# A change to a kernel

A Trainium2 kernel in raw Bass. Each change is traced through the code before it is run; then its result is given, and at the end why.

## The inputs

From the reference program:

~~~python
D_MODEL = 1024
BATCH = 1
SEQ = 256
DEPTH = 1
HEAD_DIM = 64
BRANCH_W = D_MODEL // 4
N_BRANCH = 4
N_HEADS = BRANCH_W // HEAD_DIM
SC_K = 3
SB_BLOCK = 128
SSM_GROUPS = 2
SSM_STATE = 64
SSM_CONV_K = 4
SSM_CHUNK = 256
SSM_CONV_DIM = BRANCH_W + 2 * SSM_GROUPS * SSM_STATE
MOBA_BLOCK = 256
MOBA_TOPK = 3
MOBA_QCHUNK = 128
SEQ_MULTIPLE = 256
FFN_HIDDEN = ((8 * D_MODEL + 3 * 256 - 1) // (3 * 256)) * 256
RMS_EPS = 1e-6
W_A_IN = 3 * BRANCH_W
W_B_IN = 3 * BRANCH_W
W_C_IN = BRANCH_W + SSM_CONV_DIM + N_HEADS
W_D_IN = 3 * BRANCH_W
W_G_IN = N_BRANCH * D_MODEL
IN_SPLITS = [W_A_IN, W_A_IN + W_B_IN, W_A_IN + W_B_IN + W_C_IN,
             W_A_IN + W_B_IN + W_C_IN + W_D_IN]
N_IN = W_A_IN + W_B_IN + W_C_IN + W_D_IN + W_G_IN
DEPTH_2 = 2
N_MIXERS = 2
RET_HEADS = 4
RET_QK_DIM = D_MODEL // RET_HEADS
RET_V_DIM = 2 * RET_QK_DIM
RET_QK_WIDTH = RET_HEADS * RET_QK_DIM
RET_V_WIDTH = RET_HEADS * RET_V_DIM
RET_IN_WIDTH = 2 * RET_QK_WIDTH + 2 * RET_V_WIDTH
def setup_inputs(seed=0):
    out = dict(first_inputs(seed))
    for name, value in second_inputs(seed + 1).items():
        if name != "x":
            out[name + "_2"] = value
    return out
def setup_inputs(seed=0):
    import zlib
    import numpy as np
    out = dict(_drawn_inputs(seed))
    spreads = {}
    factors = {}
    for name, (base, spread) in spreads.items():
        noise = np.random.default_rng([zlib.crc32(name.encode()), seed]).standard_normal(out[name].shape)
        drawn = base * np.exp(spread * noise) if base else spread * noise
        out[name] = __import__('jax').numpy.asarray(drawn.astype(out[name].dtype))
    for name, factor in factors.items():
        out[name] = (out[name] * factor).astype(out[name].dtype)
    return out
~~~

## The kernel

This version passes the check below. Parts that the changes do not touch are left out, as marked.

~~~python
from contextlib import ExitStack
import numpy as np
import concourse.bass as bass
from concourse import mybir
F32 = mybir.dt.float32
F32R = mybir.dt.float32r
BF16 = mybir.dt.bfloat16
I32 = mybir.dt.int32
ACT = mybir.ActivationFunctionType
ALU = mybir.AluOpType
AX = mybir.AxisListType
P = 128
S = 256
TT = S // P
D = 1024
KD = D // P
NH = 4
HD = 64
BW = 256
FF = 2816
NE = 8
FE = 3584
# ... lines 23 to 31 left out
PARAMS = {}
# ... lines 33 to 71 left out
FF_PAIRS = FF // (2 * P)
FF_ROWS = FF // (2 * P)
TILES = FE // (4 * P)
HC = FE // P
# ... lines 76 to 79 left out
RET = FF1 + 2 * FF_PAIRS + FF_ROWS
# ... lines 81 to 99 left out
class Order:
    def __init__(self, engine, sem):
        self.engine, self.sem, self.n = engine, sem, 0
    def done(self, instruction):
        instruction.then_inc(self.sem, 1)
        self.n += 1
        return self.n
    def wait(self, n=None):
        self.engine.wait_ge(self.sem, self.n if n is None else n)
class Kernel:
    def __init__(self, nc, ctx):
        self.nc, self.ctx = nc, ctx
        self.at = 16512
        self.sem = Signals(nc, ctx)
# ... lines 114 to 119 left out
    def place(self, name, shape, dtype=F32, at=None):
        size = int(np.prod(shape[1:])) * mybir.dt.size(dtype)
        if at is None:
            at = self.at
            self.at += -(-size // 32) * 32
        return self.nc.alloc_sbuf_tensor_at(name, shape, dtype, offset=at)
    def region(self, size):
        at = self.at
        self.at += size
        return at
    def allocate(self):
        place = self.place
        self.raw = place("raw", [P, NRAW, SLAB])
# ... lines 133 to 138 stand in the diff
        self.consts = place("consts", [P, NCONST])
        self.stage = place("stage", [P, NSTAGE])
        self.small = place("small", [P, 96])
        self.zero = place("zero", [P, P], BF16)
        self.eps = place("eps", [P, 1])
        self.junk = place("junk", [P, 1])
        self.root = place("root", [P, TT])
        self.ra = ra = self.region(24 * 2 * S * 4)
# ... lines 147 to 152 left out
        self.ps = self.ctx.enter_context(self.nc.psum_tensor("ps", [P, 8, 512], F32))
        self.rstd = self.ps[:, 7, S:2 * S]
        self.x_rows = place("x_rows", [P, TT, D], at=ra)
        self.out_rows = place("out_rows", [P, TT, D], at=ra)
        self.u = place("u", [P, 24, S], at=ra)
        self.y_hi = place("y_hi", [P, KD, S], F32R, at=rb)
        self.y_lo = place("y_lo", [P, KD, S], F32R, at=rb + KD * S * 4)
        self.zb = place("sb_scores", [P, NSTAGE], at=ra + 24576)
        self.sb = place("sb_softplus", [P, NSTAGE], at=ra + 24576 + 6144)
        self.zd = place("moba_scores", [P, NSTAGE], at=ra + 24576 + 12288)
        self.pd = place("moba_turned", [P, NSTAGE], at=ra + 24576 + 18432)
# ... lines 164 to 168 left out
        self.tri = place("ssm_steps", [P, NSTAGE], at=ra + 18 * 1024)
# ... lines 170 to 174 left out
        self.merged = place("merged", [P, KD, S], at=ra + 6144)
        self.m_hi = place("m_hi", [P, KD, S], F32R, at=ra + 24576)
        self.m_lo = place("m_lo", [P, KD, S], F32R, at=ra + 24576 + 8192)
        self.ff_hi = place("ff_hi", [P, FF // P, S], F32R, at=ra)
        self.ff_lo = place("ff_lo", [P, FF // P, S], F32R, at=ra + FF // P * S * 4)
        self.ff_silu = place("ff_silu", [P, 3, 2 * S], at=rb)
        self.ff_act = place("ff_act", [P, 3, 2 * S], at=rb + 6144)
        self.ret_q = place("ret_q", [P, KD, S], at=ra)
        self.ret_k = place("ret_k", [P, KD, S], at=ra + 8192)
        self.ret_v = place("ret_v", [P, TT, 2 * D], at=ra + 16384)
        self.ret_g = place("ret_g", [P, 2 * KD, S], at=ra + 32768)
# ... lines 186 to 188 left out
        self.ret_y_hi = place("ret_y_hi", [P, 2 * KD, S], F32R, at=ra)
        self.ret_y_lo = place("ret_y_lo", [P, 2 * KD, S], F32R, at=rb)
        self.ret_normed = place("ret_normed", [P, TT, 2 * BW], at=rd)
        self.fft = place("fft_features", [P, KD, 2 * S], at=ra)
        self.fft_hi = place("fft_hi", [P, KD, S], F32R, at=rb)
        self.fft_lo = place("fft_lo", [P, KD, S], F32R, at=rb + KD * S * 4)
        self.rows_hi = place("rows_hi", [P, TT, D], F32R, at=rb)
        self.rows_lo = place("rows_lo", [P, TT, D], F32R, at=rb + TT * D * 4)
        at = ra + 32768
        self.routing = {}
        for n in ("logit", "score", "first", "rest", "second", "gate", "chosen"):
            self.routing[n] = place("route_" + n, [P, TT, NE], at=at)
            at += TT * NE * 4
        self.gates = place("gates_of", [P, TT, NE + 1], at=at)
        self.places = place("place_of", [P, TT, NE + 1], at=at + 96)
        self.total = place("chosen_total", [P, NE + 1], at=at + 192)
# ... lines 205 to 220 stand in the diff
        at, _ = PARAMS[name]
        return self.params[:, at + i:at + i + n]
    def const(self, name, n=None):
        at, width = CONSTS[name]
        return self.consts[:, at:at + (n or width)]
    def slots(self, slot0):
        at = CONSTS["slot"][0] + slot0
# ... lines 228 to 234 left out
def flat(a):
    return a[:, :, :].rearrange("p k s -> p (k s)")
# ... lines 237 to 246 left out
def banks(k, first, n=3):
    return k.ps[:, first:first + n, :].rearrange("p b n -> p (b n)")
# ... lines 249 to 252 left out
def expert_slabs(gate_w, up_w, down_w):
# ... lines 254 to 257 left out
    for e in range(NE):
        hidden = lambda w, f: [w[:, e * KD + 4 * half:e * KD + 4 * half + 4, f * 4 * P:(f + 1) * 4 * P] for half in range(2)]
        back = lambda f: [down[:, e * HC + f * 4 + 2 * j:e * HC + f * 4 + 2 * j + 2, :] for j in range(2)]
# ... lines 261 to 291 left out
def sync_loads(k, sync, x, lasting):
    sync.dma_start(k.consts[:, :], lasting).then_inc(k.sem["consts_landed"], 16)
    rows = x.rearrange("a (t p) d -> p (a t) d", p=P)
    for half in range(2):
        c = slice(half * D // 2, (half + 1) * D // 2)
        sync.dma_start(k.x_rows[:, :, c], rows[:, :, c]).then_inc(k.sem[f"x_landed{half}"], 16)
# ... lines 298 to 304 left out
    sem = k.sem
# ... lines 306 to 320 left out
    pe.matmul(out, w_hi, x_hi, start=start, stop=False, **kw)
    pe.matmul(out, w_hi, x_lo, start=False, stop=False, **kw)
    return pe.matmul(out, w_lo, x_hi, start=False, stop=stop, **kw)
def clear_banks(k, pe, which):
    for b in which:
        pe.matmul(k.ps[:, b, :].rearrange("p (a n) -> p a n", n=P), k.zero[:, :],
                  k.zero[:, :].unsqueeze(1).to_broadcast([P, 4, P]), start=True, stop=True)
def tensor_features(k, pe, bank):
    hi, lo = tensor_slab(k, pe)
    hi, lo = (a.rearrange("p (k n) -> p k n", k=KD) for a in (hi, lo))
# ... lines 331 to 335 left out
    mm.then_inc(k.sem["slab_used"], 1)
def tensor_first_features(k, pe, bank, norm):
    hi, lo = tensor_slab(k, pe)
    hi, lo = (a.rearrange("p (k n) -> p k n", k=KD) for a in (hi, lo))
# ... lines 340 to 348 left out
    mm.then_inc(k.sem["slab_used"], 1)
def tensor_norm(k, pe, norm):
    sem, ps = k.sem, k.ps[:, 7, :]
# ... lines 352 to 355 left out
        mm = pe.matmul(ps[:, t:t + 1], k.sq[:, 0, t * P:(t + 1) * P], k.const("ones", 1), start=True, stop=True)
# ... lines 357 to 359 left out
        mm = pe.matmul(ps[:, S + t * P:S + (t + 1) * P], k.spread[:, t, :], k.const("ident"), start=True, stop=True)
    mm.then_inc(sem["rstd_spread"], 1)
def tensor_sum(k, pe, r, i, y_hi, y_lo, last):
    hi, lo = tensor_slab(k, pe)
    hi, lo = (a.rearrange("p (k n) -> p k n", k=2) for a in (hi, lo))
    pairs = [(c, f) for c in range(2) for f in range(KD)] if not last else \
        [(c, 2 * b + f) for b in range(4) for c in range(2) for f in range(2)]
    for c, f in pairs:
        mm = stationary_pair(pe, k.ps[:, SUM_BANK[r] + f // 2, f % 2 * S:(f % 2 + 1) * S],
                             hi[:, c, f * P:(f + 1) * P], lo[:, c, f * P:(f + 1) * P],
                             y_hi[:, 2 * i + c, :], y_lo[:, 2 * i + c, :], False, False, skip_group_check=True)
        if last and c == 1 and f % 2 and f < KD - 1:
            mm.then_inc(k.sem["sum_done"], 1)
    mm.then_inc(k.sem["slab_used"], 1)
def tensor_start(k, pe):
    sem, ps = k.sem, k.ps
# ... lines 376 to 410 left out
        mm = pe.matmul(out[:, P:S], values[:, 1, h * HD:(h + 1) * HD], tail(weights, h), start=False, stop=True)
# ... lines 412 to 420 left out
def tensor_branch(k, pe, place):
    hi, lo = tensor_slab(k, pe)
    hi, lo = (a.rearrange("p (k n) -> p k n", k=2) for a in (hi, lo))
# ... lines 424 to 432 left out
    mm.then_inc(k.sem["slab_used"], 1)
def tensor_mixers(k, pe):
    sem, ps, u, order = k.sem, k.ps, k.u, k.tensor_order
# ... lines 436 to 448 left out
        mm = pe.matmul(tail(banks(k, 0), h), key[:, P:S], q[:, P:S], start=True, stop=True)
# ... lines 450 to 459 left out
        mm = pe.matmul(wide(banks(k, 3), h), q[:, P:S], key, start=True, stop=True)
# ... lines 461 to 467 left out
        mm = pe.matmul(tail(banks(k, 0), h), k.const("suffix"), tail(k.sb, h), start=True, stop=True)
# ... lines 469 to 487 left out
        mm = pe.matmul(wide(banks(k, 0), h)[:, P:S], k.const("ones"), tail(k.tri, h), start=False, stop=True)
# ... lines 489 to 496 left out
        mm = pe.matmul(ps[:, 3 + g, S:W3], b[:, P:S], c[:, P:S], start=True, stop=True)
# ... lines 498 to 507 left out
        mm = pe.matmul(ps[:, 0, c * S:(c + 1) * S], k.const("ones"), u[:, 12 + c, :], start=True, stop=True)
# ... lines 509 to 529 left out
def tensor_feed_forward(k, pe, which):
    sem, norm, r = k.sem, (NORM2, FFN0)[which], (1, 3)[which]
    done = which * FF_PAIRS
# ... lines 533 to 548 left out
def tensor_retention(k, pe):
    sem, ps = k.sem, k.ps
    tensor_norm(k, pe, FINAL1)
    tensor_norm(k, pe, MIX0)
    for h in range(NH):
# ... lines 554 to 560 left out
        for c in range(2):
            if h:
                pe.wait_ge(sem["ret_copied"], 4 * (h - 1) + c + 1)
            hi, lo = tensor_slab(k, pe)
            hi, lo = (a.rearrange("p (k n) -> p k n", k=KD) for a in (hi, lo))
# ... lines 566 to 571 left out
            mm.then_inc(sem["slab_used"], 1)
# ... lines 573 to 614 left out
def tensor_fourier(k, pe):
    sem, ps = k.sem, k.ps
# ... lines 617 to 640 left out
    clear_banks(k, pe, range(4, 8))
# ... lines 642 to 644 left out
def tensor_route(k, pe):
    sem, ps = k.sem, k.ps
# ... lines 647 to 653 left out
    for t in range(TT):
        for half in range(2):
            for c in range(4):
                mm = pe.transpose(ps[:, 2 * t + half, c * P:(c + 1) * P], k.h32[:, 4 * half + c, t * P:(t + 1) * P], k.const("ident"))
            mm.then_inc(sem["rows_turned"], 1)
    chosen = k.routing["chosen"]
    pe.wait_ge(sem["chosen"], 1)
    pe.matmul(ps[:, 6, 0:NE], k.const("before"), chosen[:, 0, :], start=True, stop=True)
    pe.matmul(ps[:, 6, NE:2 * NE], k.const("ones"), chosen[:, 0, :], start=True, stop=False)
# ... lines 663 to 700 stand in the diff
def tensor_give_back(k, pe, e):
    for f in range(KD):
        out = k.ps[:, (2, 3, 6, 7)[f // 2], f % 2 * S:(f % 2 + 1) * S]
        pe.matmul(out, k.ye_hi[:, f * P:(f + 1) * P], k.pick_t[:, :], start=True, stop=False)
# ... lines 705 to 759 stand in the diff
    sem = k.sem
    tensor_norm(k, pe, FINAL2)
    pe.wait_ge(sem["x_scaled"], 2 * KD)
    for t in range(TT):
        for half in range(2):
            for c in range(4):
                mm = pe.transpose(k.ps[:, 2 * t + half, c * P:(c + 1) * P], k.xt[:, 4 * half + c, t * P:(t + 1) * P], k.const("ident"))
# ... lines 767 to 776 left out
def scalar_split(k, act, end=MOE + NE * PER_EXPERT):
    n = k.scalar_slab
    if n >= end:
        return
    act.wait_ge(k.raw_landed[n % NRAW], 16 * (n // NRAW + 1))
    if n >= NSPLIT:
        act.wait_ge(k.sem["slab_used"], n - NSPLIT + 1)
    act.activation(k.hi_slab(n), k.raw_slab(n), ACT.Copy).then_inc(k.sem["split_hi"], 1)
    k.scalar_slab += 1
def scalar_table(k, act, func):
    act.activation(k.junk[:, :], k.eps[:, :], func)
def scalar_square(k, act, b):
    c = slice(2 * b, 2 * b + 2)
    act.activation(k.sq[:, c, :], k.xt[:, c, :], ACT.Square).then_inc(k.sem["squared"], 1)
def scalar_root(k, act, norm):
    act.wait_ge(k.sem["norm_total"], norm + 1)
    act.activation(k.root[:, :], k.ps[:, 7, 0:TT], ACT.Sqrt, scale=1.0 / D, bias=k.eps[:, :]).then_inc(k.sem["root_ready"], 1)
def scalar_norm(k, act, norm):
# ... lines 795 to 797 left out
    for i in range(0, KD, 2):
        act.wait_ge(k.sem["h_whole"], KD * WHOLE[norm] + i + 2)
        act.activation(k.ht_hi[:, i:i + 2, :], k.h32[:, i:i + 2, :], ACT.Copy).then_inc(k.sem["h_hi"], 1)
# ... lines 801 to 807 left out
def scalar_start(k, act):
    sem = k.sem
# ... lines 810 to 817 left out
    for j in range(12):
        scalar_split(k, act)
        if j % 2 == 0:
            act.wait_ge(sem["slab_used"], PROJECT + j + 1)
            act.activation(k.u[:, 2 * j:2 * j + 2, :], pair(k.ps[:, j % NRAW, :]), ACT.Copy).then_inc(sem["u_copied_scalar"], 1)
    order, small = k.scalar_order, k.small
# ... lines 824 to 826 left out
    order.wait()
    last = order.done(act.activation(scratch, scratch, ACT.Exp, scale=-1.0))
    act.activation(rate, k.param("a_log", 0, 8), ACT.Exp)
    order.wait(last)
    act.activation(scratch, scratch, ACT.Ln, bias=1.0).then_inc(sem["steps_log"], 1)
def scalar_gate(k, act, n, raw=True):
    mix = [i for i, what in enumerate(GATES_BRANCHES) if what == "g"]
    act.wait_ge(k.sem["slab_used"], MIX + mix[n] + 1)
    act.activation(k.gate_slots[n], pair(k.ps[:, 6 + n % 2, :]), ACT.Copy if raw else ACT.Sigmoid).then_inc(k.sem["gate_out"], 1)
def scalar_y(k, act, branch, source):
    act.activation(k.y_hi[:, 2 * branch:2 * branch + 2, :], source, ACT.Copy).then_inc(k.sem["y_hi"], 1)
def scalar_mixers(k, act):
    sem, ps, u, order = k.sem, k.ps, k.u, k.scalar_order
    for bank, out in ((6, k.vb), (7, k.vd)):
        act.wait_ge(sem["values_turned"], bank - 5)
        act.activation(out[:, :, :], ps[:, bank, :].rearrange("p (t f) -> p t f", t=TT), ACT.Copy).then_inc(sem["values_copied"], 1)
# ... lines 843 to 846 left out
    order.wait()
    order.done(act.activation(k.sb[:, :], k.sb[:, :], ACT.Exp, scale=-1.0))
    order.wait()
# ... lines 850 to 866 left out
    act.activation(k.xbc_padded[:, :, 3:S + 3], u[:, 14:18, :], ACT.Copy).then_inc(sem["xbc_copied"], 1)
# ... lines 868 to 870 left out
    act.activation(k.pd[:, :], banks(k, 3), ACT.Copy).then_inc(sem["moba_copied"], 1)
# ... lines 872 to 922 left out
    def merged(q):
        act.wait_ge(sem["term_used"], 12 + q + 1)
        act.activation(k.m_hi[:, 2 * q:2 * q + 2, :], k.merged[:, 2 * q:2 * q + 2, :], ACT.Copy).then_inc(sem["merged_hi"], 1)
# ... lines 926 to 932 left out
def scalar_feed_forward(k, act, which):
    sem, norm, r = k.sem, (NORM2, FFN0)[which], (1, 3)[which]
    done, slab = which * FF_PAIRS, (FF1, FF2)[which]
    scalar_norm(k, act, norm)
    scalar_split(k, act)
    for j in range(FF_PAIRS):
# ... lines 939 to 942 left out
        act.wait_ge(sem["slab_used"], slab + 2 * j + 1)
# ... lines 944 to 946 left out
        act.activation(k.ff_hi[:, 2 * j:2 * j + 2, :], pair(k.ff_act[:, b, :]), ACT.Copy).then_inc(sem["ff_hi"], 1)
    scalar_sum(k, act, r, FF_ROWS)
def scalar_retention(k, act):
    sem, ps, order = k.sem, k.ps, k.scalar_order
# ... lines 951 to 956 left out
    for h in range(NH):
        slab = RET + 6 * h
        scalar_split(k, act)
        scalar_split(k, act)
        for c in range(2):
            scalar_split(k, act)
            act.wait_ge(sem["slab_used"], slab + 2 + c + 1)
            act.activation(k.ret_v[:, :, h * 2 * BW + c * BW:h * 2 * BW + (c + 1) * BW],
                           ps[:, 2 + c, :].rearrange("p (t f) -> p t f", t=TT), ACT.Copy).then_inc(sem["ret_copied"], 1)
        for c in range(2):
            scalar_split(k, act)
            act.wait_ge(sem["slab_used"], slab + 4 + c + 1)
# ... lines 969 to 977 left out
    def high(h):
        act.wait_ge(sem["ret_gated"], h + 1)
        act.activation(k.ret_y_hi[:, 4 * h:4 * h + 4, :], k.ret_g[:, 4 * h:4 * h + 4, :], ACT.Copy).then_inc(sem["ret_y_hi"], 1)
# ... lines 981 to 991 left out
def scalar_fourier(k, act):
    sem, ps = k.sem, k.ps
    scalar_norm(k, act, MIX1)
    scalar_split(k, act)
    for b in range(1, KD, 2):
        act.wait_ge(sem["fft_mixed"], b + 1)
        act.activation(k.fft[:, b, :], ps[:, b, :], ACT.Copy).then_inc(sem["fft_copied_scalar"], 1)
    for g in range(4):
        act.wait_ge(sem["fft_done"], g + 1)
        act.activation(k.fft_hi[:, 2 * g:2 * g + 2, :], pair(ps[:, g, :]), ACT.Copy).then_inc(sem["fft_hi"], 1)
    scalar_sum(k, act, 4, KD // 2)
def scalar_route(k, act):
    sem, col = k.sem, k.route_columns
    scalar_norm(k, act, FFN1)
    scalar_split(k, act)
    act.wait_ge(sem["top_two"], 1)
    act.activation(col[:, 8:10], col[:, 6:8], ACT.Exp).then_inc(sem["route_exp"], 1)
# ... lines 1009 to 1024 stand in the diff
            for _ in range(2):
                scalar_split(k, act, end)
            act.wait_ge(sem["slab_used"], used)
            if tile + f:
                act.wait_ge(sem["act_ready"], tile + f)
            act.activation(k.silu[:, :], ps[:, 0, :], ACT.Silu).then_inc(sem["silu"], 1)
# ... lines 1031 to 1050 stand in the diff
            scalar_split(k, act, end)
        act.wait_ge(sem["slab_used"], slab + PER_EXPERT)
# ... lines 1053 to 1059 stand in the diff
    scalar_root(k, act, FINAL2)
    for t in range(TT):
        for half in range(2):
            b = 2 * t + half
            act.wait_ge(sem["out_turned"], b + 1)
            act.activation(k.out_rows[:, t, 4 * P * half:4 * P * (half + 1)], k.ps[:, b, :], ACT.Copy).then_inc(sem["out_copied"], 1)
def scalar_program(k, act):
# ... lines 1067 to 1074 left out
def vector_split(k, dve, end=MOE + NE * PER_EXPERT):
    n = k.vector_slab
    if n >= end:
        return
    dve.wait_ge(k.sem["split_hi"], n + 1)
    dve.tensor_tensor(k.lo_slab(n), k.raw_slab(n), k.hi_slab(n).bitcast(F32), ALU.subtract).then_inc(k.sem["split_lo"], 1)
    k.vector_slab += 1
def vector_add_square(k, dve, norm, b, squared=None):
    sem, order = k.sem, k.vector_order
    dve.wait_ge(sem["squared"], (4 * norm if squared is None else squared) + b + 1)
    if b > 1:
        order.wait()
    order.done(dve.tensor_tensor(k.sq[:, 0:2, :], k.sq[:, 0:2, :], k.sq[:, 2 * b:2 * b + 2, :], ALU.add))
    if b == 3:
        order.wait()
        dve.tensor_tensor(k.sq[:, 0, :], k.sq[:, 0, :], k.sq[:, 1, :], ALU.add).then_inc(sem["squares_summed"], 1)
def vector_root(k, dve, norm):
    sem, order = k.sem, k.vector_order
    dve.wait_ge(sem["root_ready"], norm + 1)
    order.done(dve.reciprocal(k.root[:, :], k.root[:, :]))
    order.wait()
    dve.tensor_scalar(k.spread[:, 0, :], k.const("ones"), k.root[:, 0:1], None, ALU.mult)
    dve.tensor_scalar(k.spread[:, 1, :], k.const("ones"), k.root[:, 1:2], None, ALU.mult).then_inc(sem["root_spread"], 1)
    dve.wait_ge(sem["rstd_spread"], norm + 1)
def vector_norm(k, dve, norm):
    sem = k.sem
    vector_root(k, dve, norm)
    def low(i):
        dve.wait_ge(sem["h_hi"], 4 * PARTS[norm] + i // 2 + 1)
        dve.tensor_tensor(k.ht_lo[:, i:i + 2, :], k.h32[:, i:i + 2, :], k.ht_hi[:, i:i + 2, :].bitcast(F32),
                          ALU.subtract).then_inc(sem["h_lo"], 1)
# ... lines 1106 to 1122 left out
def vector_sum(k, dve, r, steps, norm):
    sem = k.sem
    for i in range(steps - 1):
        vector_split(k, dve)
    for b in range(4):
        if b < 3:
            dve.wait_ge(sem["sum_done"], 3 * r + b + 1)
        else:
            dve.wait_ge(sem["slab_used"], LAST_ROWS[r] + 1)
# ... lines 1132 to 1136 left out
def vector_start(k, dve):
    sem = k.sem
# ... lines 1139 to 1156 left out
    for j in range(12):
        vector_split(k, dve)
        if j % 2:
            dve.wait_ge(sem["slab_used"], PROJECT + j + 1)
            dve.tensor_copy(k.u[:, 2 * j:2 * j + 2, :], pair(k.ps[:, j % NRAW, :])).then_inc(sem["u_copied_vector"], 1)
    order = k.vector_order
    dve.wait_ge(sem["steps_log"], 1)
    dve.scalar_tensor_tensor(ln_gamma, x[:, 8:16], 0.0, scratch[:, 8:16], ALU.min, ALU.subtract).then_inc(sem["rates_ready"], 1)
    order.done(dve.scalar_tensor_tensor(dt, dt, 0.0, scratch[:, 0:8], ALU.max, ALU.add))
    order.wait()
    dve.scalar_tensor_tensor(step, dt, -1.0, rate, ALU.mult, ALU.mult).then_inc(sem["steps_ready"], 1)
def vector_y(k, dve, branch, source, n):
    dve.wait_ge(k.sem["y_hi"], n)
    c = slice(2 * branch, 2 * branch + 2)
    dve.tensor_tensor(k.y_lo[:, c, :], source, k.y_hi[:, c, :].bitcast(F32), ALU.subtract).then_inc(k.sem["y_lo"], 1)
def vector_mixers(k, dve):
    sem, ps, u, order = k.sem, k.ps, k.u, k.vector_order
    zb, sb, zd, ap, cp, dm, xd = k.zb, k.sb, k.zd, k.a_padded, k.xbc_padded, k.dm, k.xd
    small, dt, step, before = k.small, k.small[:, 16:24], k.small[:, 32:40], k.small[:, 48:56]
# ... lines 1176 to 1193 left out
    order.wait(masked)
    dve.tensor_reduce(top[:, 0:4], tail(zd, 0, NH), AX.X, ALU.max)
    order.done(dve.tensor_reduce(top[:, 4:8], wide(zd, 0, NH), AX.X, ALU.max))
    order.wait()
# ... lines 1198 to 1201 left out
    for j in range(3):
        order.wait()
        for c in range(2):
            tap = k.param("a_taps", 3 * c + j)
            if j == 0:
                last = dve.tensor_scalar(u[:, c, :], ap[:, c, 0:S], tap, None, ALU.mult)
            else:
                last = dve.scalar_tensor_tensor(u[:, c, :], ap[:, c, j:j + S], tap, u[:, c, :], ALU.mult, ALU.add)
        order.done(last)
    order.wait()
# ... lines 1212 to 1218 left out
    for h in range(NH):
        dve.tensor_scalar(wide(k.tri, h), prefix_ones, step[:, h:h + 1], None, ALU.mult)
        last = dve.tensor_scalar(tail(k.tri, h), k.const("prefix"), step[:, 4 + h:5 + h], None, ALU.mult)
    last.then_inc(sem["ssm_steps"], 1)
# ... lines 1223 to 1225 left out
    dve.tensor_tensor(zb[:, :], zb[:, :], banks(k, 0), ALU.subtract).then_inc(sem["sb_exponent"], 1)
    dve.wait_ge(sem["moba_exp"], 1)
    order.done(dve.reciprocal(total, total))
    order.wait()
    for t, part in ((0, tail), (1, wide)):
        for h in range(NH):
            last = dve.tensor_scalar(part(zd, h), part(zd, h), total[:, 4 * t + h:4 * t + h + 1], None, ALU.mult)
    last.then_inc(sem["moba_weights"], 1)
    vector_split(k, dve)
    vector_split(k, dve)
    order.wait(zeroed)
    dve.wait_ge(sem["xbc_copied"], 1)
    for j in range(4):
        for c in range(4):
            tap = k.param("ssm_taps", 4 * c + j)
            if j == 0:
                last = dve.tensor_scalar(u[:, 14 + c, :], cp[:, c, 0:S], tap, k.param("ssm_bias", c), ALU.mult, ALU.add)
            else:
                last = dve.scalar_tensor_tensor(u[:, 14 + c, :], cp[:, c, j:j + S], tap, u[:, 14 + c, :], ALU.mult, ALU.add)
        if j < 3:
            order.done(last)
            order.wait()
    last.then_inc(sem["xbc_convolved"], 1)
# ... lines 1249 to 1254 left out
    for h in range(NH):
        dve.scalar_tensor_tensor(wide(dm, h), wide(banks(k, 0), h), before[:, h:h + 1], ssm_wide, ALU.add, ALU.add)
        last = dve.scalar_tensor_tensor(tail(dm, h), wide(banks(k, 0), h)[:, P:S], before[:, 4 + h:5 + h], ssm_tail, ALU.add, ALU.add)
    last.then_inc(sem["ssm_segments"], 1)
    dve.wait_ge(sem["ssm_turned"], 1)
    for t in range(TT):
        for h in range(NH):
            last = dve.tensor_scalar(xd[:, t, h * HD:(h + 1) * HD], ps[:, 5, t * S + h * HD:t * S + (h + 1) * HD],
# ... lines 1263 to 1266 left out
    for g in range(2):
        group = lambda n: ps[:, 3 + g, n].unsqueeze(1).to_broadcast([P, 2, n.stop - n.start])
        dve.tensor_tensor(wide(dm, 2 * g, 2), wide(dm, 2 * g, 2), group(slice(0, S)), ALU.mult)
        last = dve.tensor_tensor(tail(dm, 2 * g, 2), tail(dm, 2 * g, 2), group(slice(S, W3)), ALU.mult)
# ... lines 1271 to 1274 left out
    for c in range(2):
        last = dve.scalar_tensor_tensor(u[:, 14 + c, :], u[:, 14 + c, :], k.param("skip", c), ps[:, c, 0:S], ALU.mult, ALU.add)
# ... lines 1277 to 1283 left out
    order.wait()
    for c in range(2):
        last = dve.scalar_tensor_tensor(u[:, 14 + c, :], u[:, 14 + c, :], k.param("ssm_norm", c), u[:, 16 + c, :], ALU.mult, ALU.mult)
    last.then_inc(sem["ssm_normed"], 1)
# ... lines 1288 to 1290 left out
    def term(n):
        q = n % 4
        chunk = k.merged[:, 2 * q:2 * q + 2, :]
        bank = pair(ps[:, term_bank(n), :])
# ... lines 1295 to 1298 left out
        dve.wait_ge(sem["slab_used"], MIX + GATES_BRANCHES.index(n // 4) + 1)
        if n < 4:
            dve.tensor_tensor(chunk, k.gate_slots[n], bank, ALU.mult).then_inc(sem["term_used"], 1)
            return
        order.done(dve.tensor_tensor(k.gate_slots[n], k.gate_slots[n], bank, ALU.mult))
        order.wait()
        dve.wait_ge(sem["term_used"], n - 3)
        dve.tensor_tensor(chunk, chunk, k.gate_slots[n], ALU.add).then_inc(sem["term_used"], 1)
    for place in range(4):
        if place:
            vector_split(k, dve)
        for q in range(4):
# ... lines 1311 to 1313 left out
            if place == 3:
                c = slice(2 * q, 2 * q + 2)
                dve.wait_ge(sem["merged_hi"], q + 1)
                dve.tensor_tensor(k.m_lo[:, c, :], k.merged[:, c, :], k.m_hi[:, c, :].bitcast(F32),
                                  ALU.subtract).then_inc(sem["merged_lo"], 1)
    vector_sum(k, dve, 0, KD // 2, NORM2)
def vector_feed_forward(k, dve, which):
    sem, norm, r = k.sem, (NORM2, FFN0)[which], (1, 3)[which]
    done, slab = which * FF_PAIRS, (FF1, FF2)[which]
    vector_norm(k, dve, norm)
    vector_split(k, dve)
    for j in range(FF_PAIRS):
# ... lines 1326 to 1328 left out
        dve.wait_ge(sem["slab_used"], slab + 2 * j + 2)
# ... lines 1330 to 1336 left out
        dve.tensor_tensor(k.ff_lo[:, c, :], pair(k.ff_act[:, b, :]), k.ff_hi[:, c, :].bitcast(F32),
                          ALU.subtract).then_inc(sem["ff_lo"], 1)
    vector_sum(k, dve, r, FF_ROWS, (FINAL1, MIX1)[which])
def vector_retention(k, dve):
    sem, ps, order = k.sem, k.ps, k.vector_order
# ... lines 1342 to 1346 left out
    for h in range(NH):
        for b, out in ((0, k.ret_q), (1, k.ret_k)):
            vector_split(k, dve)
            bank = pair(ps[:, b, :])
            dve.wait_ge(sem["slab_used"], RET + 6 * h + b + 1)
# ... lines 1352 to 1354 left out
            dve.tensor_tensor(k.ret_sin[:, :, :], bank, table(1), ALU.mult).then_inc(sem["ret_turned"], 1)
# ... lines 1356 to 1359 left out
        for _ in range(4):
# ... lines 1361 to 1366 left out
    for h in range(NH):
        order.done(dve.tensor_scalar(k.ret_decay[:, h, :, :], distances(1), rate[:, h:h + 1], None, ALU.mult))
        order.wait()
# ... lines 1370 to 1377 left out
    def norm_values(h):
        dve.wait_ge(sem["ret_rotated"], 2 * NH)
        for t in range(TT):
            bank, six, two = ps[:, 4 + t, :], stats[:, 6 * t:6 * t + 6], moments[:, 2 * t:2 * t + 2]
            dve.wait_ge(sem["ret_mixed"], 2 * h + t + 1)
            order.done(dve.bn_stats(six, bank))
            order.wait()
# ... lines 1385 to 1387 left out
            order.wait()
            if h:
                dve.wait_ge(sem["ret_norm_turned"], h)
            dve.tensor_scalar(k.ret_normed[:, t, :], bank, two[:, 0:1], six[:, 0:1], ALU.subtract, ALU.mult).then_inc(sem["ret_normed"], 1)
    def gate(h):
        dve.wait_ge(sem["ret_norm_turned"], h + 1)
        for c in range(4):
            last = dve.scalar_tensor_tensor(k.ret_g[:, 4 * h + c, :], ps[:, 6 + c // 2, c % 2 * S:(c % 2 + 1) * S],
                                            k.param("gn_gain", 4 * h + c), k.ret_g[:, 4 * h + c, :], ALU.mult, ALU.mult)
        last.then_inc(sem["ret_gated"], 1)
        c = slice(4 * h, 4 * h + 4)
        dve.wait_ge(sem["ret_y_hi"], h + 1)
        dve.tensor_tensor(k.ret_y_lo[:, c, :], k.ret_g[:, c, :], k.ret_y_hi[:, c, :].bitcast(F32),
                          ALU.subtract).then_inc(sem["ret_y_lo"], 1)
# ... lines 1402 to 1412 left out
def vector_fourier(k, dve):
    sem, ps = k.sem, k.ps
# ... lines 1415 to 1419 left out
    for g in range(4):
        dve.wait_ge(sem["fft_hi"], g + 1)
        dve.tensor_tensor(k.fft_lo[:, 2 * g:2 * g + 2, :], pair(ps[:, g, :]), k.fft_hi[:, 2 * g:2 * g + 2, :].bitcast(F32),
                          ALU.subtract).then_inc(sem["fft_lo"], 1)
    vector_sum(k, dve, 4, KD // 2, FFN1)
def vector_route(k, dve):
    sem, ps, order, col = k.sem, k.ps, k.vector_order, k.route_columns
    logit, score, first, rest, second, gate, chosen = (k.routing[n] for n in
# ... lines 1428 to 1434 left out
    def pick(values, out, top, mark):
        order.wait()
        order.done(dve.tensor_reduce(top, values[:, :, :], AX.X, ALU.max))
        order.wait()
        order.done(dve.tensor_tensor(score[:, :, :], values[:, :, :], along(top), ALU.is_equal))
        order.wait()
        order.done(dve.tensor_tensor(score[:, :, :], score[:, :, :], preference, ALU.mult))
        order.wait()
        order.done(dve.tensor_reduce(mark, score[:, :, :], AX.X, ALU.max))
        order.wait()
        order.done(dve.tensor_tensor(out[:, :, :], score[:, :, :], along(mark), ALU.is_equal))
    pick(logit, first, col[:, 0:2], col[:, 4:6])
    order.wait()
    order.done(dve.scalar_tensor_tensor(rest[:, :, :], first[:, :, :], NEG, logit[:, :, :], ALU.mult, ALU.add))
    pick(rest, second, col[:, 2:4], col[:, 4:6])
    order.wait()
    dve.tensor_tensor(chosen[:, :, :], first[:, :, :], second[:, :, :], ALU.add).then_inc(sem["chosen"], 1)
    dve.tensor_tensor(col[:, 6:8], col[:, 2:4], col[:, 0:2], ALU.subtract).then_inc(sem["top_two"], 1)
    def low_rows(i):
        t, c = i // 2, slice(i % 2 * 4 * P, (i % 2 + 1) * 4 * P)
        dve.wait_ge(sem["rows_hi"], i + 1)
        return dve.tensor_tensor(k.rows_lo[:, t, c], ps[:, i, :], k.rows_hi[:, t, c].bitcast(F32), ALU.subtract)
    low_rows(0)
    low_rows(1)
    order.done(dve.memset(k.places[:, :, NE:NE + 1], -1.0))
    dve.wait_ge(sem["counted"], 1)
    order.done(dve.scalar_tensor_tensor(k.places[:, :, 0:NE], ps[:, 6, 0:2 * NE].rearrange("p (t e) -> p t e", t=TT),
# ... lines 1462 to 1465 left out
    order.wait(placed)
    order.done(dve.tensor_scalar(k.places[:, :, 0:NE], k.places[:, :, 0:NE], -1.0, None, ALU.add))
    low_rows(3).then_inc(sem["rows_ready"], 1)
def vector_gates(k, dve):
    order, col = k.vector_order, k.route_columns
    first, second, gate = (k.routing[n] for n in ("first", "second", "gate"))
# ... lines 1472 to 1475 left out
    order.wait()
    order.done(dve.reciprocal(col[:, 12:14], col[:, 10:12]))
    order.wait()
    order.done(dve.tensor_tensor(col[:, 14:16], col[:, 8:10], col[:, 12:14], ALU.mult))
    order.wait()
    for t in range(TT):
        last = dve.tensor_scalar(gate[:, t, :], first[:, t, :], col[:, 12 + t:13 + t], None, ALU.mult)
    order.done(last)
    dve.memset(k.gates[:, :, NE:NE + 1], 0.0)
    order.wait()
# ... lines 1486 to 1503 stand in the diff
    dve.wait_ge(sem["silu"], n + 1)
    if n:
        dve.wait_ge(sem["act_turned"], n)
    dve.tensor_tensor(k.act[:, :], k.silu[:, :], k.ps[:, 1, :], ALU.mult).then_inc(sem["act_ready"], 1)
def vector_act_low(k, dve, n, which):
    dve.wait_ge(k.sem["a_hi"], n + 1)
    dve.tensor_tensor(flat(k.a_lo[which]), k.ps[:, 2, :], flat(k.a_hi[which]).bitcast(F32),
                      ALU.subtract).then_inc(k.sem["a_lo"], 1)
def vector_give_back(k, dve, n, final=None):
    sem = k.sem
    for b in range(4):
        c = slice(2 * b, 2 * b + 2)
        dve.wait_ge(sem["given_back"], 4 * n + b + 1)
        dve.tensor_tensor(k.xt[:, c, :], pair(k.ps[:, (2, 3, 6, 7)[b], :]), k.xt[:, c, :], ALU.add).then_inc(sem["given_added"], 1)
        if final is not None and b >= 2:
            vector_add_square(k, dve, FINAL2, b - 1, 4 * FINAL2 + 4 * final)
    if final is not None:
        vector_add_square(k, dve, FINAL2, 3, 4 * FINAL2 + 4 * final)
# ... lines 1522 to 1546 stand in the diff
            vector_act_low(k, dve, tile + f - 1, 0)
# ... lines 1548 to 1553 stand in the diff
            vector_split(k, dve, end)
        vector_act_low(k, dve, tile + TILES - 2, 0)
# ... lines 1556 to 1562 stand in the diff
            vector_split(k, dve, end)
# ... lines 1564 to 1570 stand in the diff
def vector_program(k, dve):
    vector_start(k, dve)
    vector_mixers(k, dve)
    vector_feed_forward(k, dve, 0)
    vector_retention(k, dve)
    vector_feed_forward(k, dve, 1)
    vector_fourier(k, dve)
# ... lines 1578 to 1585 left out
def wait_for_result(k, nc, run):
    for engine in (nc.sync, nc.gpsimd, nc.scalar, nc.vector, nc.tensor):
        engine.wait_ge(k.sem["squares_summed"], FINAL2 + 1 + run)
# ... lines 1589 to 1660 left out
~~~

## The check

Each version is built for the chip and then run in the instruction-level simulator with its race detector on. The run must end, and the outputs must be finite and agree with the reference within bounds. A version can fail by a data race, a semaphore race, a deadlock, NaN or inf, wrong values, a read of memory that it has not written, or a refusal by the build. The simulator fills memory that was never written with NaN and refuses most reads of bytes that still belong to an earlier tile.

## Change 1, to the kernel above

~~~diff
--- before.py
+++ after.py
@@ -133,6 +133,7 @@
         self.w_hi = place("w_hi", [P, NSPLIT, SLAB], F32R)
         self.w_lo = place("w_lo", [P, NSPLIT, SLAB], F32R)
         self.xt = place("xt", [P, KD, S])
+        ht = self.at
         self.ht_hi = place("ht_hi", [P, KD, S], F32R)
         self.ht_lo = place("ht_lo", [P, KD, S], F32R)
         self.params = place("params", [P, NPARAM])
@@ -205,16 +206,19 @@
         self.most = place("most_chosen", [P, 1], I32, at=at + 256)
         self.route_columns = place("route_columns", [P, 16], at=at + 288)
         at = ra
-        self.xg_hi = place("xg_hi", [P, KD, P], F32R, at=at)
-        self.xg_lo = place("xg_lo", [P, KD, P], F32R, at=at + 4096)
-        self.pick = place("pick", [P, TT, P], F32R, at=at + 8192)
-        self.pick_t = place("pick_t", [P, S], F32R, at=at + 9216)
-        self.ye_hi = place("ye_hi", [P, D], F32R, at=at + 10240)
-        self.ye_lo = place("ye_lo", [P, D], F32R, at=at + 14336)
-        self.silu = place("silu", [P, 4 * P], at=at + 18432)
-        self.act = place("act", [P, 4 * P], at=at + 20480)
-        self.a_hi = [place(f"a_hi{i}", [P, 4, P], F32R, at=at + 22528 + 4096 * i) for i in range(2)]
-        self.a_lo = [place(f"a_lo{i}", [P, 4, P], F32R, at=at + 24576 + 4096 * i) for i in range(2)]
+        self.xg_hi = [place(f"xg_hi{i}", [P, KD, 2 * P], F32R, at=(at, ht)[i]) for i in range(2)]
+        self.xg_lo = [place(f"xg_lo{i}", [P, KD, 2 * P], F32R, at=(at, ht)[i] + 8192) for i in range(2)]
+        at = ra + 16384
+        self.pick_t = place("pick_t", [P, S], F32R, at=at)
+        self.ye_hi = place("ye_hi", [P, D], F32R, at=at + 1024)
+        self.ye_lo = place("ye_lo", [P, D], F32R, at=at + 5120)
+        self.silu = place("silu", [P, 4 * P], at=at + 9216)
+        self.act = place("act", [P, 4 * P], at=at + 11264)
+        at = ra + 33280
+        self.a_hi = [place(f"a_hi{i}", [P, 4, P], F32R, at=at + 4096 * i) for i in range(2)]
+        self.a_lo = [place(f"a_lo{i}", [P, 4, P], F32R, at=at + 2048 + 4096 * i) for i in range(2)]
+        self.pick = place("pick", [P, TT, 2 * P], F32R, at=at + 8192)
+        at = ra + 33280 + 10240 - 30720
         self.columns = place("expert_columns", [P, 8], at=at + 30720)
         self.slot_gate = place("slot_gate", [P, 1], at=at + 30752)
     def param(self, name, i=0, n=1):
@@ -663,38 +667,39 @@
     pe.matmul(ps[:, 6, NE:2 * NE], k.const("before"), chosen[:, 1, :], start=False, stop=True)
     pe.matmul(ps[:, 6, 2 * NE:3 * NE], k.const("ones"), chosen[:, 0, :], start=True, stop=False)
     pe.matmul(ps[:, 6, 2 * NE:3 * NE], k.const("ones"), chosen[:, 1, :], start=False, stop=True).then_inc(sem["counted"], 1)
-def tensor_gather(k, pe, e):
-    for f in range(KD):
-        out = k.ps[:, 6 + f // 4, f % 4 * P:(f % 4 + 1) * P]
+def tensor_gather(k, pe, half):
+    for f in range(4 * half, 4 * half + 4):
+        out = k.ps[:, 6 + f % 4 // 2, f % 2 * S:(f % 2 + 1) * S]
         n = 0
         for t in range(TT):
             for part in (k.rows_hi, k.rows_lo):
                 mm = pe.matmul(out, part[:, t, f * P:(f + 1) * P], k.pick[:, t, :], start=n == 0, stop=n == 3)
                 n += 1
     mm.then_inc(k.sem["gathered"], 1)
-def tensor_hidden(k, pe, bank):
+def tensor_hidden(k, pe, bank, e):
+    x_hi, x_lo, own = k.xg_hi[e // 2 % 2], k.xg_lo[e // 2 % 2], slice(e % 2 * P, (e % 2 + 1) * P)
     for half in range(2):
         hi, lo = tensor_slab(k, pe)
         hi, lo = (a.rearrange("p (k n) -> p k n", k=4) for a in (hi, lo))
         for c in range(4):
             i = 4 * half + c
-            pe.matmul(k.ps[:, bank, :], k.xg_hi[:, i, :], hi[:, c, :], start=i == 0, stop=False)
-            pe.matmul(k.ps[:, bank, :], k.xg_hi[:, i, :], lo[:, c, :], start=False, stop=False)
-            mm = pe.matmul(k.ps[:, bank, :], k.xg_lo[:, i, :], hi[:, c, :], start=False, stop=i == KD - 1)
+            pe.matmul(k.ps[:, bank, :], x_hi[:, i, own], hi[:, c, :], start=i == 0, stop=False)
+            pe.matmul(k.ps[:, bank, :], x_hi[:, i, own], lo[:, c, :], start=False, stop=False)
+            mm = pe.matmul(k.ps[:, bank, :], x_lo[:, i, own], hi[:, c, :], start=False, stop=i == KD - 1)
         mm.then_inc(k.sem["slab_used"], 1)
 def tensor_turn_act(k, pe, n):
     pe.wait_ge(k.sem["act_ready"], n + 1)
     for c in range(4):
         mm = pe.transpose(k.ps[:, 2, c * P:(c + 1) * P], k.act[:, c * P:(c + 1) * P], k.const("ident"))
     mm.then_inc(k.sem["act_turned"], 1)
-def tensor_down(k, pe, half, which):
+def tensor_down(k, pe, half, which, first=False):
     a_hi, a_lo = k.a_hi[which], k.a_lo[which]
     hi, lo = tensor_slab(k, pe)
     hi, lo = (a.rearrange("p (k n) -> p k n", k=2) for a in (hi, lo))
     for c in range(2):
         for n in range(2):
             out, w = k.ps[:, 4 + n, :], slice(n * 512, (n + 1) * 512)
-            pe.matmul(out, a_hi[:, 2 * half + c, :], hi[:, c, w], start=False, stop=False, skip_group_check=True)
+            pe.matmul(out, a_hi[:, 2 * half + c, :], hi[:, c, w], start=first and c == 0, stop=False, skip_group_check=True)
             pe.matmul(out, a_hi[:, 2 * half + c, :], lo[:, c, w], start=False, stop=False, skip_group_check=True)
             mm = pe.matmul(out, a_lo[:, 2 * half + c, :], hi[:, c, w], start=False, stop=False, skip_group_check=True)
     mm.then_inc(k.sem["slab_used"], 1)
@@ -705,55 +710,58 @@
         mm = pe.matmul(out, k.ye_lo[:, f * P:(f + 1) * P], k.pick_t[:, :], start=False, stop=True)
         if f % 2:
             mm.then_inc(k.sem["given_back"], 1)
+def tensor_turn_pick(k, pe, e):
+    ps, own = k.ps, slice(e % 2 * P, (e % 2 + 1) * P)
+    pe.wait_ge(k.sem["gates_copied"], e + 1)
+    for t in range(TT):
+        pe.transpose(ps[:, 3, t * P:(t + 1) * P], k.pick[:, t, own].bitcast(F32), k.const("ident"))
+    for t in range(TT):
+        mm = pe.matmul(ps[:, 3, S:S + 1], k.pick[:, t, own].bitcast(F32), k.columns[:, 4 + t:5 + t], start=t == 0, stop=t == TT - 1)
+    mm.then_inc(k.sem["pick_turned"], 1)
 def tensor_experts(k, pe, run):
     sem, ps = k.sem, k.ps
-    pe.wait_ge(sem["pick_built"], run * (NE + 1) + 1)
+    pairs = NE // 2
+    pe.wait_ge(sem["pick_built"], run * pairs + 1)
     pe.wait_ge(sem["rows_ready"], 1)
-    tensor_gather(k, pe, 0)
-    pe.wait_ge(sem["xg_lo"], run * (NE + 1) + 1)
-    pe.wait_ge(sem["y_cleared"], run + 1)
+    for half in range(2):
+        if run or half:
+            pe.wait_ge(sem["xg_lo"], 2 * run * pairs + half)
+        tensor_gather(k, pe, half)
+    pe.wait_ge(sem["xg_lo"], 2 * run * pairs + 2)
     for e in range(run * NE, run * NE + NE):
-        tile, back = e * TILES, (e + run) * 4
+        tile = e * TILES
         first = e == run * NE
         if not first:
             pe.wait_ge(sem["silu"], tile)
-        tensor_hidden(k, pe, 0)
+        tensor_hidden(k, pe, 0, e)
         if not first:
             pe.wait_ge(sem["ye_lo"], e)
-        tensor_give_back(k, pe, e)
-        tensor_hidden(k, pe, 1)
-        pe.wait_ge(sem["gates_copied"], e + 1)
-        pe.wait_ge(sem["given_added"], back + 2)
-        for t in range(TT):
-            pe.transpose(ps[:, 3, t * P:(t + 1) * P], k.pick[:, t, :].bitcast(F32), k.const("ident"))
-        for t in range(TT):
-            mm = pe.matmul(ps[:, 3, S:S + 1], k.pick[:, t, :].bitcast(F32), k.columns[:, 4 + t:5 + t], start=t == 0, stop=t == TT - 1)
-        mm.then_inc(sem["pick_turned"], 1)
-        pe.wait_ge(sem["given_added"], back + 1)
-        clear_banks(k, pe, (4, 5))
-        for f in range(1, TILES - 1):
+            tensor_give_back(k, pe, e)
+        tensor_hidden(k, pe, 1, e)
+        for f in range(1, TILES):
             pe.wait_ge(sem["silu"], tile + f)
-            tensor_hidden(k, pe, 0)
+            tensor_hidden(k, pe, 0, e)
+            if not first:
+                pe.wait_ge(sem["given_added"], 4 * e)
             tensor_turn_act(k, pe, tile + f - 1)
-            tensor_hidden(k, pe, 1)
+            if f == 2:
+                tensor_turn_pick(k, pe, e)
+            if f in (4, 5) and e % 2 and e < run * NE + NE - 1:
+                pe.wait_ge(sem["pick_built"], e // 2 + 2)
+                if f == 5:
+                    pe.wait_ge(sem["xg_lo"], e + 2)
+                tensor_gather(k, pe, f - 4)
+            tensor_hidden(k, pe, 1, e)
             pe.wait_ge(sem["a_lo"], tile + f)
-            for half in range(2):
-                tensor_down(k, pe, half, 0)
-        pe.wait_ge(sem["silu"], tile + TILES - 1)
-        tensor_hidden(k, pe, 0)
-        tensor_turn_act(k, pe, tile + TILES - 2)
-        pe.wait_ge(sem["pick_built"], e + run + 2)
-        pe.wait_ge(sem["given_added"], back + 4)
-        tensor_gather(k, pe, e + 1)
-        tensor_hidden(k, pe, 1)
-        pe.wait_ge(sem["a_lo"], tile + TILES - 1)
-        tensor_down(k, pe, 0, 0)
-        tensor_turn_act(k, pe, tile + TILES - 1)
-        tensor_down(k, pe, 1, 0)
+            tensor_down(k, pe, 0, 0, f == 1)
+            if f == TILES - 1:
+                tensor_turn_act(k, pe, tile + f)
+            tensor_down(k, pe, 1, 0)
         pe.wait_ge(sem["a_lo"], tile + TILES)
         for half in range(2):
             tensor_down(k, pe, half, 1)
-        pe.wait_ge(sem["xg_lo"], e + run + 2)
+        if e % 2 and e < run * NE + NE - 1:
+            pe.wait_ge(sem["xg_lo"], e + 3)
     pe.wait_ge(sem["ye_lo"], run * NE + NE)
     tensor_give_back(k, pe, NE)
 def tensor_finish(k, pe):
@@ -1009,16 +1017,21 @@
     for i in range(4):
         act.wait_ge(sem["rows_turned"], i + 1)
         act.activation(k.rows_hi[:, i // 2, i % 2 * 4 * P:(i % 2 + 1) * 4 * P], k.ps[:, i, :], ACT.Copy).then_inc(sem["rows_hi"], 1)
+def gathered(k, n):
+    c = slice(n % 2 * 4, n % 2 * 4 + 4)
+    return k.xg_hi[n // 2 % 2][:, c, :], k.xg_lo[n // 2 % 2][:, c, :], banks(k, 6, 2).rearrange("p (f s) -> p f s", f=4)
 def scalar_gathered(k, act, n):
-    act.wait_ge(k.sem["gathered"], n)
-    act.activation(flat(k.xg_hi), k.ps[:, 6:8, :].rearrange("p b n -> p (b n)"), ACT.Copy).then_inc(k.sem["xg_hi"], 1)
+    hi, _, bank = gathered(k, n)
+    act.wait_ge(k.sem["gathered"], n + 1)
+    act.activation(hi, bank, ACT.Copy).then_inc(k.sem["xg_hi"], 1)
 def scalar_act(k, act, n, which):
     act.wait_ge(k.sem["act_turned"], n + 1)
     act.activation(flat(k.a_hi[which]), k.ps[:, 2, :], ACT.Copy).then_inc(k.sem["a_hi"], 1)
 def scalar_experts(k, act, run):
     sem, ps = k.sem, k.ps
     end = MOE + (run + 1) * NE * PER_EXPERT
-    scalar_gathered(k, act, run * (NE + 1) + 1)
+    for half in range(2):
+        scalar_gathered(k, act, run * NE + half)
     for e in range(run * NE, run * NE + NE):
         tile, slab = e * TILES, MOE + e * PER_EXPERT
         def silu(f, used):
@@ -1031,20 +1044,20 @@
         silu(0, slab + 2)
         for _ in range(2):
             scalar_split(k, act, end)
-        act.wait_ge(sem["pick_turned"], e + 1)
-        act.activation(k.pick_t[:, :], ps[:, 3, 0:S], ACT.Copy)
-        act.activation(k.slot_gate[:, :], ps[:, 3, S:S + 1], ACT.Copy).then_inc(sem["slot_gated"], 1)
-        for f in range(1, TILES - 1):
+        for f in range(1, TILES):
             silu(f, slab + 6 * f)
             scalar_act(k, act, tile + f - 1, 0)
-            for _ in range(4):
+            for _ in range(2):
                 scalar_split(k, act, end)
-        silu(TILES - 1, slab + 6 * TILES - 6)
-        scalar_act(k, act, tile + TILES - 2, 0)
-        for _ in range(2):
-            scalar_split(k, act, end)
-        act.wait_ge(sem["slab_used"], slab + 6 * TILES - 4)
-        scalar_gathered(k, act, e + run + 2)
+            if f == 2:
+                act.wait_ge(sem["pick_turned"], e + 1)
+                act.activation(k.pick_t[:, :], ps[:, 3, 0:S], ACT.Copy)
+                act.activation(k.slot_gate[:, :], ps[:, 3, S:S + 1], ACT.Copy).then_inc(sem["slot_gated"], 1)
+            if f in (4, 5) and e % 2 and e < run * NE + NE - 1:
+                scalar_gathered(k, act, e + f - 3)
+            if f < TILES - 1:
+                for _ in range(2):
+                    scalar_split(k, act, end)
         scalar_split(k, act, end)
         scalar_act(k, act, tile + TILES - 1, 1)
         for _ in range(3):
@@ -1053,7 +1066,7 @@
         act.wait_ge(sem["slot_gated"], e + 1)
         act.activation(k.ye_hi[:, :], ps[:, 4:6, :].rearrange("p b n -> p (b n)"), ACT.Copy, scale=k.slot_gate[:, :]).then_inc(sem["ye_hi"], 1)
     for b in range(4):
-        act.wait_ge(sem["given_added"], (run + 1) * 4 * (NE + 1) - 4 + b + 1)
+        act.wait_ge(sem["given_added"], (run + 1) * 4 * NE - 4 + b + 1)
         scalar_square(k, act, b)
 def scalar_finish(k, act):
     sem = k.sem
@@ -1486,18 +1499,18 @@
     for t in range(TT):
         last = dve.scalar_tensor_tensor(k.gates[:, t, 0:NE], second[:, t, :], col[:, 14 + t:15 + t], gate[:, t, :], ALU.mult, ALU.add)
     order.done(last)
-def vector_pick(k, dve, e, slots):
+def vector_pick(k, dve, pair_of, slots):
     order = k.vector_order
     order.wait()
-    order.done(dve.tensor_copy(k.columns[:, 0:TT], k.places[:, :, e:e + 1].rearrange("p t e -> p (t e)")))
-    order.wait()
-    for t in range(TT):
-        last = dve.tensor_scalar(k.pick[:, t, :], slots, k.columns[:, t:t + 1], None, ALU.is_equal)
+    for e in range(2):
+        for t in range(TT):
+            last = dve.tensor_scalar(k.pick[:, t, e * P:(e + 1) * P], slots,
+                                     k.places[:, t, 2 * pair_of + e:2 * pair_of + e + 1], None, ALU.is_equal)
     last.then_inc(k.sem["pick_built"], 1)
 def vector_gathered(k, dve, n):
-    dve.wait_ge(k.sem["xg_hi"], n)
-    dve.tensor_tensor(flat(k.xg_lo), k.ps[:, 6:8, :].rearrange("p b n -> p (b n)"), flat(k.xg_hi).bitcast(F32),
-                      ALU.subtract).then_inc(k.sem["xg_lo"], 1)
+    hi, lo, bank = gathered(k, n)
+    dve.wait_ge(k.sem["xg_hi"], n + 1)
+    dve.tensor_tensor(lo, bank, hi.bitcast(F32), ALU.subtract).then_inc(k.sem["xg_lo"], 1)
 def vector_act(k, dve, n, used):
     sem = k.sem
     dve.wait_ge(sem["slab_used"], used)
@@ -1522,25 +1535,24 @@
 def vector_experts(k, dve, run):
     sem, order = k.sem, k.vector_order
     end, slots = MOE + (run + 1) * NE * PER_EXPERT, k.slots(run * P)
-    dve.memset(k.ye_hi[:, :].bitcast(F32), 0.0)
-    dve.memset(k.ye_lo[:, :].bitcast(F32), 0.0)
-    dve.memset(k.pick_t[:, :].bitcast(F32), 0.0).then_inc(sem["y_cleared"], 1)
     vector_pick(k, dve, 0, slots)
     if run == 0:
         vector_gates(k, dve)
-    vector_gathered(k, dve, run * (NE + 1) + 1)
+    for half in range(2):
+        vector_gathered(k, dve, run * NE + half)
     for e in range(run * NE, run * NE + NE):
         tile, slab, i = e * TILES, MOE + e * PER_EXPERT, e - run * NE
         for _ in range(2):
             vector_split(k, dve, end)
-        vector_give_back(k, dve, e + run)
+        if i:
+            vector_give_back(k, dve, e - 1)
         for _ in range(2):
             vector_split(k, dve, end)
+        vector_act(k, dve, tile, slab + 4)
         order.wait()
+        if e:
+            dve.wait_ge(sem["pick_turned"], e)
         dve.tensor_copy(k.columns[:, 4:4 + TT], k.gates[:, :, i:i + 1].rearrange("p t e -> p (t e)")).then_inc(sem["gates_copied"], 1)
-        vector_act(k, dve, tile, slab + 4)
-        dve.wait_ge(sem["pick_turned"], e + 1)
-        vector_pick(k, dve, i + 1, slots)
         for f in range(1, TILES - 1):
             for _ in range(2):
                 vector_split(k, dve, end)
@@ -1548,6 +1560,11 @@
             for _ in range(2):
                 vector_split(k, dve, end)
             vector_act(k, dve, tile + f, slab + 6 * f + 2)
+            if f == 3 and i % 2 and i < NE - 1:
+                dve.wait_ge(sem["pick_turned"], e + 1)
+                vector_pick(k, dve, i // 2 + 1, slots)
+            if f in (4, 5) and i % 2 and i < NE - 1:
+                vector_gathered(k, dve, e + f - 3)
             for _ in range(2):
                 vector_split(k, dve, end)
         for _ in range(2):
@@ -1556,7 +1573,6 @@
         for _ in range(2):
             vector_split(k, dve, end)
         vector_act(k, dve, tile + TILES - 1, slab + 6 * TILES - 4)
-        vector_gathered(k, dve, e + run + 2)
         vector_split(k, dve, end)
         vector_act_low(k, dve, tile + TILES - 1, 1)
         for _ in range(3):
@@ -1564,7 +1580,7 @@
         dve.wait_ge(sem["ye_hi"], e + 1)
         dve.scalar_tensor_tensor(k.ye_lo[:, :], k.ps[:, 4:6, :].rearrange("p b n -> p (b n)"), k.slot_gate[:, :],
                                  k.ye_hi[:, :].bitcast(F32), ALU.mult, ALU.subtract).then_inc(sem["ye_lo"], 1)
-    vector_give_back(k, dve, (run + 1) * (NE + 1) - 1, run)
+    vector_give_back(k, dve, (run + 1) * NE - 1, run)
 def vector_finish(k, dve):
     k.vector_order = Order(dve, k.sem["vector_finish_order"])
     vector_norm_in_place(k, dve, FINAL2)
~~~

### Trace

1. The hunks in order.
- allocate: `ht` records the address of ht_hi.
- allocate: xg_hi/xg_lo become two buffers (ra and ht), pick widens to 2*P, and pick_t, ye, silu, act, a_hi, a_lo, pick, columns and slot_gate move inside ra.
- tensor_gather works in halves on banks 6 and 7. tensor_hidden takes `e` and an `own` slice. tensor_down gets `first`.
- tensor_turn_pick is new (bank 3). tensor_experts drops clear_banks and y_cleared and renumbers given_added, pick_built and xg_lo.
- Scalar: `gathered` is a helper by half, pick_t is copied at f==2, and given_added is renumbered.
- Vector: vector_pick builds a pair straight from places, the memsets go, and gates_copied moves after vector_act.

2. Constants: TILES = 3584/512 = 7. Each expert uses 4 hidden slabs per tile and 2 down slabs, so 42. In the new loop, hidden0 of tile f ends at slab_used 6f, hidden1 at 6f+2 and the downs at 6f+4; the last two downs bring 42. The scalar waits `slab + 6 * f` and vector waits `slab + 6 * f + 2` match these. Vector splits are 4 + 5*6 + 2 + 2 + 1 + 3 = 42, so the lead is kept.

3. pick_built: run 0 gives 1 at the start, then one at each of i = 1, 3, 5, so 4 per run. The tensor waits `e // 2 + 2` give 2, 3, 4, and run 1 starts at 5. These agree.

4. xg_lo and gathered: two per pair, 8 per run. At e=1 scalar_gathered gets n = 2 at f=4 and n = 3 at f=5, buffer n//2%2 = 1. tensor_hidden at e=2 reads e//2%2 = 1. The PE wait at f=5 is xg_lo ≥ 3, and at the end of e=1 it is ≥ 4. For run 1, n = 8 selects buffer 0 and e=8 also selects 0. The counts close.

5. given_added: give-backs now happen at e = 1..7 and once at the end, 8 per run. vector_give_back n = e-1 waits given_back up to 4e, and the PE waits given_added ≥ 4*e before turn_act writes bank 2. At e=9 that is 32 + 4 = 36. The scalar tail waits up to 32 for run 0. No gap appears.

6. Is the accumulation in banks 4 and 5 started correctly without clear_banks? `start=first and c == 0` holds at f==1, half 0, once per bank, each output covering all 512 columns. The Trainium skill's PSUM page says the first matmul's flag clears the bits of the bank and overwrites; later ones accumulate. The earlier reader of the banks is ye_lo, which the PE waits for before that expert's give-back, or at the end of the run. This holds.

7. Banks 3, 6 and 7: turn_pick at f=2 follows given_added ≥ 4e. Gather at f=4 does too, and the second half waits for xg_lo of the first. Give-back at e=2 follows xg_lo ≥ 4. pick is rewritten at f==3 after `pick_turned, e + 1`, and the previous gather's PE reads precede that in queue order. Closed by these waits.

8. Deadlock: at f=4 vector_act waits for hidden1, which the PE issues after the gather. The gather needs pick_built, issued on vector at f=3. scalar_gathered needs only the PE gather. No cycle is visible.

9. Space: xg_hi[1] takes 8*256*4 = 8192 bytes at ht and xg_lo[1] the next 8192, exactly ht_hi and ht_lo. In ra: xg[0] covers 0–16384, pick_t 16384–17408, ye_hi to 21504, ye_lo to 25600, silu to 27648, act to 29696. All of these are clear of 32768.

10. The second group starts at `at = ra + 33280`. What lives there? Routing starts at `at = ra + 32768`, seven tensors of TT*NE*4 = 64 bytes each, ending at 33216. Then gates [P,2,9] takes 72 bytes: 33216–33288. places at +96: 33312–33384. total: 33408–33444. most: 33472–33476. route_columns: 33504–33568. a_hi[0] is 4*128*4 = 2048 bytes, 33280–35328. So a_hi[0] covers all of places, total, most and route_columns, and the last two elements of gates, index 16 being gates[:, 1, 7].

11. Are those bytes still needed after the first a_hi[0] write? scalar_act(n=0) writes it at e=0, f=1. `vector_pick(k, dve, i // 2 + 1, slots)` runs at e=1, f=3 and reads `k.places[:, t, 2 * pair_of + e:...]` as the compare value. By then a_hi[0] has been written for tiles 0–5 and 7–9. Nothing rewrites places in the printed expert code. In the old layout a_hi and a_lo lay at ra + 22528–30720, clear of these bytes.

12. Effect: the values read are activation data, bytes 32–104 of a_hi[0], i.e. columns 8–25 of chunk c=0. `is_equal` against slot numbers almost never matches, so pick for pairs 1, 2 and 3 is about zero. Then xg is zero, act is zero, and experts 2–7 give back nothing. These are finite numbers. Expert 7's gate for t=1 is overwritten as well. most is also clobbered; where it is read is left out.

13. Could the race detector speak first? vector_pick at e=1, f=3 reads places after vector_act(10) has raised act_ready to 11. The next a_hi[0] write, scalar_act(10), waits for act_turned 11, which the PE raises after hidden0 of f=4 and act_ready 11. Hidden0 consumes slabs up to 24. Before the pick, vector has made 4+6+6+4 = 20 splits plus its lead. With a lead under 4, a split issued after the pick lies in the chain and orders the read; with 4 or more nothing does.

14. The gates copy at i=7 behaves alike: it now follows vector_act(49), and scalar_act(49) needs slabs up to 6 against 4 plus the lead. A lead of 2 or more leaves it unordered. The initial splits stand in left-out lines, so the lead cannot be fixed. A race is possible, not certain.

15. Weighing: counts, banks and waits hold. The placement of a_hi[0] over places destroys the slot numbers of experts 2–7 on every schedule, so finite but wrong outputs are forecast. A data race on the same bytes is the main alternative.

Verdict before the run: it gives wrong values (chance of passing: 3 in 100).

### Result

The version read memory that it had not written, or went out of bounds.

~~~text
RuntimeError: Attempt to read data for sbuf tensor place_of_114 (id: 71) accessed memory that's potentially conflicting with
  - a_hi0_127 (line 125, 
~~~

## Trying a fix

Steps 10 to 12 found this fault. The tensor read, place_of_114, is `places` at ra + 33312; the conflicting a_hi0_127 starts at ra + 33280, from the change's `at = ra + 33280`. The group must start after route_columns, which ends at ra + 33568.

~~~diff
--- before.py
+++ after.py
@@ -215,9 +215,9 @@
         self.silu = place("silu", [P, 4 * P], at=at + 9216)
         self.act = place("act", [P, 4 * P], at=at + 11264)
-        at = ra + 33280
+        at = ra + 33568
         self.a_hi = [place(f"a_hi{i}", [P, 4, P], F32R, at=at + 4096 * i) for i in range(2)]
         self.a_lo = [place(f"a_lo{i}", [P, 4, P], F32R, at=at + 2048 + 4096 * i) for i in range(2)]
         self.pick = place("pick", [P, TT, 2 * P], F32R, at=at + 8192)
-        at = ra + 33280 + 10240 - 30720
+        at = ra + 33568 + 10240 - 30720
         self.columns = place("expert_columns", [P, 8], at=at + 30720)
         self.slot_gate = place("slot_gate", [P, 1], at=at + 30752)
~~~

a_hi[0] then begins where route_columns ends, so gates, places, total and most also stay intact. The buffers and pick end at ra + 43808, columns at ra + 43840 and slot_gate at ra + 43844, inside the 49152 bytes of the region. The semaphore counts do not move. The remaining risk is a tensor placed in left-out lines or an ordering fault that the refused read hid; both look unlikely. Chance of passing: 86 in 100.

The patched version passed the check.

The pass confirms that moving the group off `places` and `gates` removes the refused read and that no other fault shows in this check; the patched version was not run on a chip. The two edits were tested together. The patch cures the overlap, adds no order and keeps the whole change; it gives up 288 bytes of the region.

## Why change 1 failed

The rule that decides the case is stated with the check: most reads of bytes that hold another tile's data are refused. The likely refused read is the one that step 11 names; the message itself shows no read instruction.

In the kernel before the change a_hi and a_lo ended at ra + 22528 + 8192 = 30720, below routing.

On a chip the result would be wrong too (not run): by the code's addresses it would compare slots with activations.

The trace in hindsight. Steps 10 and 11 have the cause with the right bytes and the likely read. Step 12 went wrong: "These are finite numbers" followed the overwritten bytes as a chip would, and step 15 kept that reading, "so finite but wrong outputs are forecast". It was assumed that the simulator would let the read through. The check says that it "refuses most reads of bytes that still belong to an earlier tile", and as the message shows the run stops at the read, before any output is compared.

Step 12 is also too narrow. Run 1, if it is executed (the calls are left out), begins with `vector_pick(k, dve, 0, slots)`, which reads places after a_hi[0] has been written, so experts 0 and 1 of that run lose their slots too. Its claim that the picks of pairs 2 and 3 are about zero does not follow either: once pair 1 gathers zeros, a_hi[0] of experts 2 and 3 holds exact zeros, and these would match slot 0 if the slot numbers, whose values are left out, begin at 0, so experts 4 to 7 could give back wrong values instead of nothing.

The possible races of steps 13 and 14 sit on the same overlap. The patched version does not have them, because a_hi[0] no longer touches places or gates.

To carry over. When a change moves hand-placed buffers, add up every tensor in the region in bytes and check which overlapped ones are read later. If such a read follows another tile's write to the same bytes, with no new write of its own tensor in between, forecast the simulator's refusal, which meets most such reads, ahead of wrong values.
